# A change to a kernel

A Trainium2 kernel in raw Bass. Each change is traced through the code before it is run; then its result is given, and at the end why.

## The inputs

From the reference program:

~~~python
D_MODEL = 1024
BATCH = 1
SEQ = 256
DEPTH = 1
A_HEADS = 8
A_HEAD_DIM = 64
A_WIDTH = A_HEADS * A_HEAD_DIM
DILATED_PATTERNS = ((128, 1), (512, 4), (2048, 16))
BAND_BLOCK = 128
B_HEADS = 4
QK_NOPE_DIM = 128
QK_ROPE_DIM = 64
QK_HEAD_DIM = QK_NOPE_DIM + QK_ROPE_DIM
V_HEAD_DIM = 128
Q_LORA_RANK = 256
KV_LORA_RANK = 256
B_WIDTH = B_HEADS * V_HEAD_DIM
ROPE_THETA = 10000.0
Q_BLOCK = 128
MIX_WIDTH = A_WIDTH + B_WIDTH
IN_PROJ_WIDTH = 3 * A_WIDTH + Q_LORA_RANK + KV_LORA_RANK + QK_ROPE_DIM
NUM_BUCKETS = 32
MAX_DISTANCE = 2048
N_EXPERTS = 32
TOP_K = 4
D_FF = D_MODEL
SWIGLU_LIMIT = 7.0
SWIGLU_ALPHA = 1.702
EXPERT_BLOCK = 256
RMS_EPS = 1e-6
kernel_name = 'hybrid_dilated_mla_moe_block'
_drawn_inputs = setup_inputs
def setup_inputs(seed: int = 0) -> dict:
    key = jax.random.key(seed)
    ks = jax.random.split(key, 20)
    f32 = jnp.float32
    def nrm(k, shape, scale):
        return jax.random.normal(k, shape, f32) * scale
    def gain(k, shape):
        return 1.0 + 0.02 * jax.random.normal(k, shape, f32)
    L = DEPTH
    return {
        'x': nrm(ks[0], (BATCH, SEQ, D_MODEL), 1.0),
        'attn_norm_g': gain(ks[1], (L, D_MODEL)),
        'w_in': nrm(ks[2], (L, D_MODEL, IN_PROJ_WIDTH), D_MODEL ** -0.5),
        'a_q_norm_g': gain(ks[3], (L, A_HEAD_DIM)),
        'a_k_norm_g': gain(ks[4], (L, A_HEAD_DIM)),
        'rel_bias': nrm(ks[5], (NUM_BUCKETS, A_HEADS), 0.5),
        'q_a_norm_g': gain(ks[6], (L, Q_LORA_RANK)),
        'w_q_b': nrm(ks[7], (L, Q_LORA_RANK, B_HEADS * QK_HEAD_DIM), Q_LORA_RANK ** -0.5),
        'kv_a_norm_g': gain(ks[8], (L, KV_LORA_RANK)),
        'w_kv_b': nrm(ks[9], (L, KV_LORA_RANK, B_HEADS * (QK_NOPE_DIM + V_HEAD_DIM)), KV_LORA_RANK ** -0.5),
        'b_q_norm_g': gain(ks[10], (L, QK_HEAD_DIM)),
        'b_k_norm_g': gain(ks[11], (L, QK_HEAD_DIM)),
        'w_out': nrm(ks[12], (L, MIX_WIDTH, D_MODEL), MIX_WIDTH ** -0.5),
        'ffn_norm_g': gain(ks[13], (L, D_MODEL)),
        'router_w': nrm(ks[14], (L, D_MODEL, N_EXPERTS), D_MODEL ** -0.5),
        'router_b': nrm(ks[15], (L, N_EXPERTS), 0.01),
        'w_gate_up': nrm(ks[16], (L, N_EXPERTS, D_MODEL, 2 * D_FF), D_MODEL ** -0.5),
        'b_gate_up': nrm(ks[17], (L, N_EXPERTS, 2 * D_FF), 0.02),
        'w_down': nrm(ks[18], (L, N_EXPERTS, D_FF, D_MODEL), D_FF ** -0.5),
        'b_down': nrm(ks[19], (L, N_EXPERTS, D_MODEL), 0.02),
    }
def setup_inputs(seed=0):
    import zlib
    import numpy as np
    out = dict(_drawn_inputs(seed))
    spreads = {}
    factors = {'attn_norm_g': 3.108,
     'a_q_norm_g': 2.935,
     'a_k_norm_g': 6.662,
     'q_a_norm_g': 4.427,
     'b_q_norm_g': 3.984,
     'b_k_norm_g': 4.424,
     'b_gate_up': 5.194,
     'b_down': 21.341,
     'kv_a_norm_g': 3.209,
     'ffn_norm_g': 2.863,
     'router_b': 10.185}
    for name, (base, spread) in spreads.items():
        noise = np.random.default_rng([zlib.crc32(name.encode()), seed]).standard_normal(out[name].shape)
        drawn = base * np.exp(spread * noise) if base else spread * noise
        out[name] = jnp.asarray(drawn.astype(out[name].dtype))
    for name, factor in factors.items():
        out[name] = (out[name] * factor).astype(out[name].dtype)
    return out
~~~

## The kernel

This version passes the check below. Parts that the changes do not touch are left out, as marked.

~~~python
from contextlib import ExitStack
import numpy as np
# ... lines 3 to 8 stand in the diff
AX = mybir.AxisListType.X
P = 128
SEQ, D = 256, 1024
TT = SEQ // P
KD = D // P
HALF = 512
A_HEADS, A_DIM, A_WIDTH = 8, 64, 512
B_HEADS, NOPE, ROPE, V_DIM = 4, 128, 64, 128
QK_DIM = NOPE + ROPE
LORA = 256
# ... lines 19 to 21 left out
EXPERTS, TOP_K, FF = 32, 4, 1024
LIMIT, ALPHA = 7.0, 1.702
EPS = 1e-6
BUCKETS, MAX_DIST = 32, 2048
NEG = -1e30
LOW = -3e38
SLOT = 64
MAX_MORE = 16
# ... lines 30 to 36 stand in the diff
    before = np.triu(np.ones((P, P), np.float32), 1)
    ones = np.ones((P, P), np.float32)
    q, k = np.arange(P)[:, None], np.arange(P)[None, :]
    causal = np.concatenate([np.zeros((P, P)), np.where(k <= q, 0.0, NEG)], 1).astype(np.float32)
    inv = (np.float32(10000.0) ** (-np.arange(0, ROPE, 2, dtype=np.float32) / np.float32(ROPE))).astype(np.float32)
    ang = np.arange(SEQ, dtype=np.float32)[:, None] * inv[None, :]
    cos, sin = np.cos(ang).astype(np.float32), np.sin(ang).astype(np.float32)
    cc = np.concatenate([cos, cos], 1).reshape(TT, P, ROPE).transpose(1, 0, 2).reshape(P, TT * ROPE)
# ... lines 45 to 51 stand in the diff
    log_b = half + (np.log(df / half) / np.float32(np.log(MAX_DIST / half)) * half).astype(np.int32)
    bucket = np.where(d < half, np.maximum(d, 0), np.minimum(log_b, BUCKETS - 1))
    count = sum(((d >= 0) & (d <= w) & (d % r == 0)).astype(np.float32) for w, r in ((128, 1), (512, 4), (2048, 16)))
    onehot = (bucket[None, :] == np.arange(BUCKETS)[:, None]).astype(np.float32)
# ... lines 56 to 62 stand in the diff
        assert len(set(self.names)) == len(self.names)
    def at(self, name):
        return self.names.index(name) + 1
    def done(self, name, instruction):
        assert self.names[self.next] == name, (self.names[self.next], name)
        self.next += 1
        instruction.then_inc(self.sem, 1)
def layer_kernel(nc, x, attn_norm_g, w_in, a_q_norm_g, a_k_norm_g, rel_bias, q_a_norm_g, w_q_b, kv_a_norm_g,
                 w_kv_b, b_q_norm_g, b_k_norm_g, w_out, ffn_norm_g, router_w, router_b, w_gate_up, b_gate_up,
                 w_down, b_down, c_all, c_rel, out):
    with ExitStack() as ctx:
        def sb(name, shape, dt=F32):
            return ctx.enter_context(nc.sbuf_tensor(name, shape, dt))
        def sem(name):
            return ctx.enter_context(nc.semaphore(name))
        ring = sb("ring", [P, 2 * KD * 2 * FF])
        dring = sb("dring", [P, KD * D])
        GU = [ring[:, b * KD * 2 * FF:(b + 1) * KD * 2 * FF].rearrange("p (k n) -> p k n", k=KD) for b in range(2)]
# ... lines 81 to 90 stand in the diff
        gq_rope = sb("gq_rope", [P, ROPE])
        gk_rope = sb("gk_rope", [P, ROPE])
# ... lines 93 to 98 stand in the diff
        rs1 = short[:, 768:1024].rearrange("p (h r) -> p h r", h=B_HEADS)
# ... lines 100 to 102 left out
        slot_e = sb("slot_e", [1, SLOTS], I32)
        turns = sb("turns", [1, 2], I32)
        dram_bias = nc.dram_tensor("dram_bias", (A_HEADS, P, 384), F32)
        def cut(t, at, n):
            return t[:, at:at + n]
        c0 = 0
        ident = cut(ca, c0, P); c0 += P
        iota = cut(ca, c0, 64); c0 += 64
        before = cut(ca, c0, P); c0 += P
        ones = cut(ca, c0, P); c0 += P
        causal = cut(ca, c0, 2 * P); c0 += 2 * P
        cos2 = cut(ca, c0, TT * ROPE).rearrange("p (t r) -> p t r", t=TT); c0 += TT * ROPE
# ... lines 115 to 120 stand in the diff
        def chunks_of(g, chunks=NCHUNK, groups=GROUPS):
# ... lines 122 to 139 left out
        bias_a = tcut(A_HEADS * SEQ).rearrange("p (h t) -> p h t", h=A_HEADS)
# ... lines 141 to 160 left out
        s0 = 0
# ... lines 162 to 165 left out
        r_x, r_2 = scut(TT), scut(TT)
# ... lines 167 to 174 left out
        g_den = scut(TT)
# ... lines 176 to 182 stand in the diff
            r0 += n
            return rt[:, r0 - n:r0]
        pos = rcut(TT * EXPERTS).rearrange("p (t e) -> p t e", t=TT)
        gate = rcut(TT * EXPERTS).rearrange("p (t e) -> p t e", t=TT)
        slot_first = rcut(SLOTS)
        rel_pos = [rcut(TT) for _ in range(2)]
        slot_gate = [rcut(TT) for _ in range(2)]
        R = sqw
# ... lines 191 to 196 left out
        table_in = R[0:EXPERTS, 320:320 + 3 * MORE]
        tdist = R[0:EXPERTS, 400:400 + MORE]
# ... lines 199 to 212 stand in the diff
        y_banks = bank[4:8]
        y_acc = [y_banks[0:2], y_banks[2:4]]
        jobs = [("gA", "dve", "gA")]
# ... lines 216 to 237 left out
        jobs += [(f"hT{t}{g}", "dve", f"hT{t}{g}") for t, g in ((0, 0), (1, 0), (0, 1))]
# ... lines 239 to 249 stand in the diff
                     + ["pK0", "pK1"]
# ... lines 251 to 253 left out
                     + [f"{n}{t}" for t in range(2) for n in ("tnk", "trq", "trk", "tak")]
# ... lines 255 to 260 stand in the diff
                    + [f"{n}{t}" for t in range(2) for n in ("sumq", "rq", "sumk", "addk", "rk", "sumA", "rAq", "rAk", "nscale", "kpe", "kscale")]
                    + [f"{n}{t}" for t in range(2) for n in ("tnq", "taq")]
# ... lines 263 to 268 stand in the diff
                    + ["posr0", "pos0", "posr1", "pos1", "sel00", "sel01", "cnt", "x1", "x2", "x3"]
# ... lines 270 to 273 left out
        POOL = Steps(pool_steps,
# ... lines 275 to 306 stand in the diff
        @block.sync
        def _(sp):
            w_rows = w_in[0].rearrange("(k p) n -> p k n", p=P)
            w_out_rows = w_out[0].rearrange("(k p) n -> p k n", p=P)
            sp.dma_start(xs[:, 0, :], x[0, 0:P, :]).then_inc(ld["x0"], 16)
            sp.dma_start(ca[:, 0:P], c_all[:, 0:P]).then_inc(ld["ident"], 16)
            sp.dma_start(xs[:, 1, :], x[0, P:SEQ, :]).then_inc(ld["x1"], 16)
            for k in range(0, KD, KD // 2):
                sp.dma_start(w_c[:, k:k + KD // 2], w_rows[:, k:k + KD // 2, C_COL:C_COL + 512]).then_inc(ld[f"wC{2 * k // KD}"], 16)
            sp.dma_start(w_kpe, w_rows[:, :, KPE_COL:KPE_COL + ROPE]).then_inc(ld["wE"], 16)
            for k in range(0, KD, KD // 2):
                sp.dma_start(w_k[:, k:k + KD // 2], w_rows[:, k:k + KD // 2, 512:1024]).then_inc(ld[f"wK{2 * k // KD}"], 16)
            sp.dma_start(ca[:, P:], c_all[:, P:]).then_inc(ld["const"], 16)
# ... lines 320 to 323 left out
            sp.wait_ge(dve_steps, DVE.at("rel"))
            sp.dma_start(dram_bias[:, :, :], rel_rev.unsqueeze(1).to_broadcast([A_HEADS, P, 384])).then_inc(st_bias, 16)
            sp.dma_start(w_out_sb[0], w_out_rows[:, :, 0:HALF]).then_inc(ld["wout0"], 16)
            sp.wait_ge(st_bias, 16)
            sp.dma_start(bias_a, bass.AP(dram_bias, P - 1, [[384 - 1, P], [P * 384, A_HEADS], [1, SEQ]])).then_inc(ld["bias_a"], 16)
            sp.dma_start(w_out_sb[1], w_out_rows[:, :, HALF:D]).then_inc(ld["wout1"], 16)
# ... lines 330 to 384 left out
        def _(pe):
            def begin(name):
                n = job_at[name]
                if n >= 8:
                    _, engine, step = jobs[n - 8]
                    if engine == "dve":
                        pe.wait_ge(dve_steps, DVE.at(step))
                    else:
                        pe.wait_ge(act_steps, ACTS.at(step))
                return bank[n % 8]
# ... lines 395 to 521 left out
            def logits(t):
                b = begin(f"lg{t}")
                for k in range(KD):
                    if k % 4 == 0:
                        pe.wait_ge(dve_steps, DVE.at(f"hT{t}{k // 4}"))
# ... lines 527 to 538 left out
            pe.wait_ge(dve_steps, DVE.at("mask0"))
# ... lines 540 to 542 left out
            pe.wait_ge(dve_steps, DVE.at("mask1"))
            PE.done("rank1", nc.tensor.matmul(b[:, 0:EXPERTS], before, mask[:, 1, :], start=False, stop=True))
# ... lines 545 to 555 stand in the diff
                    for h in range(2):
                        last = nc.tensor.matmul(y_acc[t][h][:, :], GT[:, t * P:(t + 1) * P], y_sb[:, h, :],
# ... lines 558 to 629 stand in the diff
            def own(name):
                act.wait_ge(act_steps, ACTS.at(name))
            act.dma_start(gr_a[:, :], attn_norm_g[0].rearrange("(k p) -> k p", p=P)).then_inc(ld["g_attn"], 16)
            for at, g, n in ((0, ffn_norm_g, 8), (8, q_a_norm_g, 2), (10, kv_a_norm_g, 2)):
                act.dma_start(gr[at:at + n, :], g[0].rearrange("(k p) -> k p", p=P)).then_inc(ld["gains"], 16)
            for at, g in ((12, a_q_norm_g), (13, a_k_norm_g)):
                act.dma_start(gr[at:at + 1, :].rearrange("p (h n) -> p h n", h=2),
                              g[0:1, :].unsqueeze(1).to_broadcast([1, 2, A_DIM])).then_inc(ld["gains"], 16)
            for at, g in ((14, b_q_norm_g), (15, b_k_norm_g)):
                act.dma_start(gr[at:at + 1, :], g[0:1, 0:NOPE]).then_inc(ld["gains"], 16)
            act.dma_start(gq_rope[:, :], b_q_norm_g[0:1, NOPE:QK_DIM].to_broadcast([P, ROPE])).then_inc(ld["gains"], 16)
            act.dma_start(gk_rope[:, :], b_k_norm_g[0:1, NOPE:QK_DIM].to_broadcast([P, ROPE])).then_inc(ld["gains"], 16)
            act.dma_start(rel_tab, c_rel[:, :]).then_inc(ld["rel"], 16)
            act.dma_start(rel_sb, rel_bias[:, :]).then_inc(ld["rel"], 16)
            act.dma_start(router_bias[:, :], router_b[0:1, :].to_broadcast([P, EXPERTS])).then_inc(ld["small"], 16)
# ... lines 645 to 649 left out
            def scaled(name, o, n, r):
                act.wait_ge(pe_steps, PE.at(name))
                ACTS.done(name, nc.scalar.activation(o, bank[job_at[name] % 8][:, 0:n], ACT.Copy, scale=r))
            for t in range(TT):
# ... lines 654 to 657 left out
                for g, n in ((0, "sqc"), (1, "sqc_b")):
                    ACTS.done(f"{n}{t}", nc.scalar.activation(sq[:, 0:LORA], pr[:, t, C_COL + g * LORA:C_COL + (g + 1) * LORA], ACT.Square,
                                                              scale=float(LORA) ** -0.5, accum_out=r_c[:, t, g:g + 1]))
# ... lines 661 to 665 left out
            for t in range(TT):
# ... lines 667 to 681 left out
                if t:
                    act.wait_ge(dve_steps, DVE.at(f"sumA{t - 1}"))
                ACTS.done(f"sqa{t}", nc.scalar.activation(sq[:, 0:1024], pr[:, t, 0:1024], ACT.Square))
            scaled("pV0", pr[:, 0, 1024:1536], 512, r_x[:, 0:1])
            def copied(name, o, i):
                act.wait_ge(pe_steps, PE.at(name))
# ... lines 688 to 690 left out
            act.wait_ge(ld["bias_a"], 16)
# ... lines 692 to 697 left out
            for t in range(TT):
                act.wait_ge(dve_steps, DVE.at(f"max{t}"))
# ... lines 700 to 703 left out
            for g in range(0, 6, 2):
                copied(f"P1{g}", probT1[g], bank[job_at[f"P1{g}"] % 8][:, :])
# ... lines 706 to 714 stand in the diff
                ACTS.done(f"sq2_{t}{g}", nc.scalar.activation(hn[:, t, half], xs[:, t, half], ACT.Square, scale=float(D) ** -0.5,
                                                              accum_out=ss_2[:, t, g:g + 1]))
# ... lines 717 to 723 stand in the diff
            square(1, 1)
            normalise(1)
            for t in range(TT):
# ... lines 727 to 745 stand in the diff
                    last.then_inc(y_ready, 1)
        @block.vector
        def _(dve):
            V = nc.vector
            def own(name):
                dve.wait_ge(dve_steps, DVE.at(name))
            def ps(name, rows=P):
                dve.wait_ge(pe_steps, PE.at(name))
                return bank[job_at[name] % 8][0:rows, :]
# ... lines 755 to 765 left out
            for t in range(TT):
                dve.wait_ge(act_steps, ACTS.at(f"sqx{t}"))
# ... lines 768 to 843 left out
            def mean2(t):
                dve.wait_ge(act_steps, ACTS.at(f"sq2_{t}1"))
# ... lines 846 to 848 left out
            def logits(t):
                src = ps(f"lg{t}")
                dve.wait_ge(pool_steps, POOL.at(f"p2{t}"))
                DVE.done(f"lg{t}", V.scalar_tensor_tensor(lg[:, t, 0:EXPERTS], src[:, 0:EXPERTS], r_2[:, t:t + 1], router_bias[:, :],
                                                          ALU.mult, ALU.add))
            def choose(t):
# ... lines 855 to 859 left out
                own(f"top{t}")
# ... lines 861 to 870 stand in the diff
            mean2(0)
# ... lines 872 to 884 left out
            for t in range(TT):
                src = ps(f"rank{t}")
                DVE.done(f"posr{t}", V.scalar_tensor_tensor(pos[:, t, :], src[:, 0:EXPERTS], 1.0, mask[:, t, :], ALU.add, ALU.mult))
                own(f"posr{t}")
# ... lines 889 to 895 stand in the diff
            DVE.done("x1", V.tensor_scalar(extra[0:E], cnt[0:E], float(SLOT), None, ALU.is_gt))
# ... lines 897 to 900 left out
            for t in range(TT):
                dve.wait_ge(act_steps, ACTS.at(f"exp{t}"))
# ... lines 903 to 905 left out
                own(f"gden{t}")
# ... lines 907 to 913 stand in the diff
            DVE.done("tge", V.tensor_scalar(tlow, tdist, 0.0, None, ALU.is_ge))
# ... lines 915 to 917 left out
            own("tA")
# ... lines 919 to 925 stand in the diff
                    if engine == "act":
                        dve.wait_ge(act_steps, ACTS.at(step))
# ... lines 928 to 934 stand in the diff
            DVE.done("turns_less", V.tensor_scalar(turns[0:1, 1:2], pairs[0:1], float(EXPERTS // 2 - 1), None, ALU.add))
            DVE.done("turns", V.tensor_scalar(turns[0:1, 0:1], pairs[0:1], float(EXPERTS // 2), None, ALU.add))
            DVE.done("slots_e", V.tensor_copy(slot_e[0:1, EXPERTS:SLOTS], table[0:1, 2 * MORE:3 * MORE]))
            DVE.done("main_e", V.tensor_copy(slot_e[0:1, 0:EXPERTS], expert_id[0:1, :]))
# ... lines 939 to 960 stand in the diff
                    dve.wait_ge(gate_ready, n + 1)
                    dve.wait_ge(up_ready, n + 1)
# ... lines 963 to 971 stand in the diff
                    V.tensor_tensor(y_out[:, t, h * HALF:(h + 1) * HALF], y_acc[t][h][:, :], xs[:, t, h * HALF:(h + 1) * HALF],
                                    ALU.add).then_inc(out_ready, 1)
        @block.gpsimd
        def _(pool):
            G = nc.gpsimd
            def own(name):
                pool.wait_ge(pool_steps, POOL.at(name))
# ... lines 979 to 984 left out
            def root(name, r, n, made):
                pool.wait_ge(dve_steps, DVE.at(made))
                POOL.done(name, G.tensor_tensor(r, r, minus_half[:, :].to_broadcast([P, n]), ALU.pow))
# ... lines 988 to 994 left out
            pool.wait_ge(ld["gains"], 16 * GAIN_DMAS)
            for t in range(TT):
                k = k_rot[:, t, :]
                pool.wait_ge(act_steps, ACTS.at(f"pE{t}"))
# ... lines 999 to 1003 left out
            for t in range(TT):
                q = sq[:, 1024 + t * 512:1280 + t * 512].rearrange("p (h r) -> p h r", h=4)
                pool.wait_ge(act_steps, ACTS.at(f"qbb{t}"))
# ... lines 1007 to 1012 left out
                root(f"pq{t}", r_q[:, t, :], 4, f"rq{t}")
# ... lines 1014 to 1038 stand in the diff
    import numpy as _np
# ... lines 1040 to 1043 left out
    c_all, c_rel = constants()
# ... lines 1045 to 1056 left out
~~~

## The check

Each version is built for the chip and then run in the instruction-level simulator with its race detector on. The run must end, and the outputs must be finite and agree with the reference within bounds. A version can fail by a data race, a semaphore race, a deadlock, NaN or inf, wrong values, a read of memory that it has not written, or a refusal by the build. The simulator fills memory that was never written with NaN and refuses most reads of bytes that still belong to an earlier tile.

## Change 1, to the kernel above

~~~diff
--- before.py
+++ after.py
@@ -3,6 +3,7 @@
 import concourse.bass as bass
 from concourse import mybir
 F32 = mybir.dt.float32
+BF16 = mybir.dt.bfloat16
 I32 = mybir.dt.int32
 ALU = mybir.AluOpType
 ACT = mybir.ActivationFunctionType
@@ -30,7 +31,7 @@
 MORE = MAX_MORE + 2
 SLOTS = EXPERTS + MORE
 GAIN_DMAS = 9
-NCHUNK, DCHUNK = 8, 4
+NCHUNK, DCHUNK = 4, 2
 def constants():
     eye = np.eye(P, dtype=np.float32)
     iota = np.tile(np.arange(64, dtype=np.float32), (P, 1))
@@ -45,7 +46,8 @@
     ss = np.concatenate([-sin, sin], 1).reshape(TT, P, ROPE).transpose(1, 0, 2).reshape(P, TT * ROPE)
     row = np.arange(P, dtype=np.float32)[:, None]
     slot_expert = np.tile(np.arange(EXPERTS, dtype=np.float32), (P, 1))
-    c_all = np.concatenate([eye, iota, before, ones, causal, cc, ss, row, slot_expert], 1)
+    eye3 = np.tile(np.eye(EXPERTS, dtype=np.float32), (4, 1))
+    c_all = np.concatenate([eye, iota, before, ones, causal, cc, ss, row, slot_expert, eye3], 1)
     d = 255 - np.arange(384)
     df = np.maximum(d, 1).astype(np.float32)
     half = BUCKETS // 2
@@ -56,7 +58,7 @@
     lnc = np.where(count > 0, np.log(np.maximum(count, 1)), NEG).astype(np.float32)
     c_rel = np.concatenate([onehot, np.tile(lnc, (BUCKETS, 1))], 1)
     return np.ascontiguousarray(c_all, np.float32), np.ascontiguousarray(c_rel, np.float32)
-C_ALL_W = P + 64 + P + P + 2 * P + TT * ROPE * 2 + 1 + EXPERTS
+C_ALL_W = P + 64 + P + P + 2 * P + TT * ROPE * 2 + 1 + 2 * EXPERTS
 class Steps:
     def __init__(self, sem, names):
         self.sem, self.names, self.next = sem, list(names), 0
@@ -81,10 +83,10 @@
         DN = dring[:, :].rearrange("p (k n) -> p k n", k=KD)
         xs = sb("xs", [P, TT, D])
         hn = sb("hn", [P, TT, D])
-        mt = sb("mt", [P, 7040])
+        mt = sb("mt", [P, 7168])
         ca = sb("ca", [P, C_ALL_W])
-        st = sb("st", [P, 256])
-        rt = sb("rt", [P, 320])
+        st = sb("st", [P, 128])
+        rt = sb("rt", [P, 192])
         gains = sb("gains", [P, 24])
         gr_a = sb("gr_a", [8, P])
         gr = sb("gr", [16, P])
@@ -93,6 +95,8 @@
         router_bias = sb("router_bias", [P, EXPERTS])
         sqw = sb("sqw", [P, 1280])
         k_rot = sb("k_rot", [P, TT, ROPE])
+        ffn_gain_pk = sb("ffn_gain_pk", [P, KD])
+        onehot = sb("onehot", [P, 2, SLOT], BF16)
         short = sb("short", [P, KD * ROPE + 2 * B_HEADS * ROPE])
         w_kpe = short[:, 0:512].rearrange("p (k n) -> p k n", k=KD)
         rs0 = short[:, 512:768].rearrange("p (h r) -> p h r", h=B_HEADS)
@@ -115,6 +119,7 @@
         sin2 = cut(ca, c0, TT * ROPE).rearrange("p (t r) -> p t r", t=TT); c0 += TT * ROPE
         row_id = cut(ca, c0, 1); c0 += 1
         expert_id = cut(ca, c0, EXPERTS); c0 += EXPERTS
+        eye3 = cut(ca, c0, EXPERTS); c0 += EXPERTS
         assert c0 == C_ALL_W
         GROUPS = 4
         GROUP = KD * 2 * FF // GROUPS
@@ -176,7 +181,7 @@
         n_m1 = scut(TT)
         gain_a, gain_b = scut(1), scut(1)
         cnt, extra, cum = scut(1), scut(1), scut(1)
-        assert s0 <= 256
+        assert s0 <= 128
         r0 = 0
         def rcut(n):
             nonlocal r0
@@ -199,14 +204,15 @@
         tlow = R[0:EXPERTS, 440:440 + MORE]
         table = R[:, 480:480 + 3 * MORE]
         pairs = R[:, 560:561]
-        xeT = [mt[:, 0:512], mt[:, 512:1024]]
-        g_sb, u_sb, h_sb = mt[:, 1024:1536], mt[:, 1536:2048], mt[:, 2048:2560]
+        PAIR = 2 * SLOT
+        xeT = mt[:, 0:1024].rearrange("p (k j) -> p k j", k=KD)
+        g_sb, u_sb, s_sb = mt[:, 1024:1536], mt[:, 1536:2048], mt[:, 2048:2560]
         hT = mt[:, 2560:3072]
-        GT = mt[:, 4608:4864]
-        sel = [mt[:, 4096 + 128 * b:4224 + 128 * b].rearrange("p (t j) -> p t j", t=TT) for b in range(2)]
-        selG = mt[:, 4352:4608].rearrange("p (t b j) -> p t b j", t=TT, b=2)
-        onehot = [mt[:, 4864 + 64 * b:4928 + 64 * b] for b in range(2)]
-        b_gu = mt[:, 4992:7040]
+        sel = mt[:, 3072:3328].rearrange("p (t j) -> p t j", t=TT)
+        selG = mt[:, 3328:3584].rearrange("p (t j) -> p t j", t=TT)
+        GT = mt[:, 3584:3840]
+        bias_rest = mt[0:3 * EXPERTS, 4096:6144]
+        b_gu = mt[:, 6144:7168].bitcast(BF16)
         y_out = xs
         bank = [ctx.enter_context(nc.psum_tensor(f"bank{i}", [P, HALF], F32)) for i in range(8)]
         ps_gate, ps_up, ps_a, ps_b = bank[0:4]
@@ -239,11 +245,11 @@
         jobs += [("oP11", "dve", "oP11"), ("lg0", "dve", "lg0"), ("hT11", "dve", "hT11"), ("lg1", "dve", "lg1")]
         jobs += [("rank0", "dve", "posr0"), ("rank1", "dve", "posr1"), ("cnt", "dve", "cnt")]
         jobs += [("y_zero2", "", ""), ("y_zero3", "", "")]
-        jobs += [("gather0", "", ""), ("cum", "dve", "cum"), ("table", "dve", "table"), ("gateT", "", "")]
         job_at = {n: i for i, (n, _, _) in enumerate(jobs)}
         assert bank[job_at["y_zero2"] % 8] is y_banks[2]
+        cum_bank, gate_bank, table_bank = bank[0], bank[1], bank[0]
         pe_steps, dve_steps, act_steps, pool_steps = sem("pe_steps"), sem("dve_steps"), sem("act_steps"), sem("pool_steps")
-        PE = Steps(pe_steps, [n for n, _, _ in jobs if n not in ("y_zero2", "y_zero3", "gather0")])
+        PE = Steps(pe_steps, [n for n, _, _ in jobs if n not in ("y_zero2", "y_zero3")] + ["cum", "table", "gateT"])
         ACTS = Steps(act_steps,
                      ["sqx0", "sqx1"]
                      + [f"{n}{t}" for t in range(2) for n in ("pC", "pE", "sqc", "sqc_b", "sqe")]
@@ -255,6 +261,7 @@
                      + [f"e{t}{h}" for t in range(2) for h in range(12)] + ["pV1"]
                      + [f"P1{g}" for g in range(0, 6, 2)]
                      + [f"mT{t}{g}" for t in range(2) for g in range(2)]
+                     + ["bias_hi", "bias_mid1", "bias_mid2", "bias_low"]
                      + ["sq2_00", "sq2_10", "sq2_01", "hn0", "sq2_11", "hn1", "exp0", "exp1"])
         DVE = Steps(dve_steps,
                     ["gA", "xT00", "xT01", "xT10", "xT11", "rx0", "rx1", "rc0", "rc1", "gB", "ga", "gb", "cT0", "cT1", "rel"]
@@ -263,6 +270,7 @@
                     + [x for n, (t, hs) in heads_of.items() if t == 0 for x in [f"{n}{h}" for h in hs]] + ["max0"]
                     + [x for n, (t, hs) in heads_of.items() if t == 1 for x in [f"{n}{h}" for h in hs]] + ["max1"]
                     + ["rden0", "P00", "P01", "P02", "vA0", "vB0", "rden1", "P11", "P13", "P15", "vA1", "vB1"]
+                    + ["bias_rest1", "bias_rest2"]
                     + ["oP00", "oP10", "oP01", "r20", "hT00", "hT10", "hT01", "oP11", "r21", "low", "low4", "first0", "lg0", "hT11"]
                     + [f"{n}0" for n in ("max8_", "top", "nm1_", "rep", "mask")] + ["lg1"]
                     + [f"{n}1" for n in ("max8_", "top", "nm1_", "rep", "mask")]
@@ -275,32 +283,31 @@
                      ["half", "px0", "px1", "pc0", "pc1"]
                      + [f"{n}{t}" for t in range(2) for n in ("gk", "kc", "ks1", "ks2", "kadd")]
                      + [f"{n}{t}" for t in range(2) for n in ("gq", "qc", "qs1", "qs2", "qadd", "pq", "pk", "pa")]
-                     + ["zero_y", "zero_b", "zero_G", "onehot0", "p20", "p21"])
+                     + ["zero_y", "p20", "p21", "zero_G"])
         ld = {n: sem("ld_" + n) for n in ("x0", "x1", "g_attn", "gains", "ident", "const", "wC0", "wC1", "wE", "wK0", "wK1", "wQ", "wV", "lora", "rel", "small", "wout0", "wout1",
-                                          "bias_a", "b_gu", "b_dn")}
+                                          "bias_a", "b_gu", "b_dn", "gain_pk")}
         st_bias = sem("st_bias")
         st_out = sem("st_out")
         gu_loaded = [[sem(f"gu_loaded{b}{c}") for c in range(NCHUNK)] for b in range(2)]
         dn_loaded = [sem(f"dn_loaded{c}") for c in range(DCHUNK)]
         gu_used, dn_used = sem("gu_used"), sem("dn_used")
-        select_steps, sel_ready = sem("select_steps"), sem("sel_ready")
+        select_steps, sel_ready, onehot_ready = sem("select_steps"), sem("sel_ready"), sem("onehot_ready")
         xet_done, xet_ready = sem("xet_done"), sem("xet_ready")
         gt_done, gt_ready = sem("gt_done"), sem("gt_ready")
         gate_ready, up_ready, upgate_ready = sem("gate_ready"), sem("up_ready"), sem("upgate_ready")
         sig_ready, h_ready = sem("sig_ready"), sem("h_ready")
         t_done, hT_ready = sem("t_done"), sem("hT_ready")
         y_ready, y_final, out_ready = sem("y_ready"), sem("y_final"), sem("out_ready")
-        SEL_OPS = 3
+        SEL_OPS = 4
         def fill(t, c):
             return t[:, c * (KD // NCHUNK):(c + 1) * (KD // NCHUNK), :]
         def gu_dram(e, c):
-            rows = D // NCHUNK
             w = w_gate_up[e] if isinstance(e, int) else w_gate_up[bass.ds(e, 1)].rearrange("a d f -> (a d) f")
-            return w[c * rows:(c + 1) * rows, :].rearrange("(k p) f -> p k f", p=P)
+            return w.rearrange("(p k) f -> p k f", k=KD)[:, c * (KD // NCHUNK):(c + 1) * (KD // NCHUNK), :]
         def dn_dram(e, c):
             rows = FF // DCHUNK
             w = w_down[e] if isinstance(e, int) else w_down[bass.ds(e, 1)].rearrange("a d f -> (a d) f")
-            return w[c * rows:(c + 1) * rows, :].rearrange("(k p) f -> p k f", p=P)
+            return w[c * rows:(c + 1) * rows, :].rearrange("(p k) f -> p k f", p=P)
         def dn_fill(c):
             return DN[:, c * (KD // DCHUNK):(c + 1) * (KD // DCHUNK), :]
         block = ctx.enter_context(nc.Block())
@@ -545,11 +552,11 @@
             b = begin("cnt")
             nc.tensor.matmul(b[0:EXPERTS, 0:1], mask[:, 0, :], ones[:, 0:1], start=True, stop=False)
             PE.done("cnt", nc.tensor.matmul(b[0:EXPERTS, 0:1], mask[:, 1, :], ones[:, 0:1], start=False, stop=True))
-            def gather(b, ps, blocks=range(KD)):
+            def gather(blocks=range(KD)):
                 for k in blocks:
+                    o = (ps_a if k < KD // 2 else ps_b)[:, (k % 4) * PAIR:(k % 4 + 1) * PAIR]
                     for t in range(TT):
-                        last = nc.tensor.matmul(ps[:, k * SLOT:(k + 1) * SLOT], hn[:, t, k * P:(k + 1) * P], sel[b][:, t, :],
-                                                start=t == 0, stop=t == TT - 1)
+                        last = nc.tensor.matmul(o, hn[:, t, k * P:(k + 1) * P], sel[:, t, :], start=t == 0, stop=t == TT - 1)
                 return last
             def scatter(stop):
                 for t in range(TT):
@@ -558,72 +565,72 @@
                                                 start=False, stop=stop, skip_group_check=True)
                         if stop:
                             last.then_inc(y_final, 1)
-            slot0 = begin("gather0")
+            def add_bias(b):
+                for u, ps in enumerate((ps_gate, ps_up)):
+                    for h in range(2):
+                        nc.tensor.matmul(ps[64 * h:64 * h + 64, :], onehot[0:3 * EXPERTS, b, :],
+                                         b_gu[0:3 * EXPERTS, u * FF + h * HALF:u * FF + (h + 1) * HALF], start=False, stop=False)
             pe.wait_ge(dve_steps, DVE.at("sel01"))
             pe.wait_ge(act_steps, ACTS.at("hn1"))
-            gather(0, slot0, range(0, 2))
-            b = begin("cum")
+            gather(range(0, 2))
             pe.wait_ge(dve_steps, DVE.at("x3"))
-            PE.done("cum", nc.tensor.matmul(b[0:EXPERTS, 0:1], before[0:EXPERTS, 0:EXPERTS], extra[0:EXPERTS, :], start=True, stop=True))
-            gather(0, slot0, range(2, 5))
-            b = begin("table")
+            PE.done("cum", nc.tensor.matmul(cum_bank[0:EXPERTS, 0:1], before[0:EXPERTS, 0:EXPERTS], extra[0:EXPERTS, :], start=True, stop=True))
+            gather(range(2, 5))
             pe.wait_ge(dve_steps, DVE.at("tE"))
-            PE.done("table", nc.tensor.matmul(b[:, 0:3 * MORE], ones[0:EXPERTS, :], table_in, start=True, stop=True))
-            b = begin("gateT")
-            for t in range(TT):
-                last = nc.tensor.transpose(b[0:EXPERTS, t * P:(t + 1) * P], gate[:, t, :], ident)
+            PE.done("table", nc.tensor.matmul(table_bank[:, 0:3 * MORE], ones[0:EXPERTS, :], table_in, start=True, stop=True))
+            for t in range(TT):
+                last = nc.tensor.transpose(gate_bank[0:EXPERTS, t * P:(t + 1) * P], gate[:, t, :], ident)
             PE.done("gateT", last)
-            gather(0, slot0, range(5, KD)).then_inc(xet_done, 1)
+            gather(range(5, KD)).then_inc(xet_done, 1)
             pe.wait_ge(dve_steps, DVE.at("turns"))
             pe.wait_ge(ld["b_dn"], 16)
-            pe.wait_ge(pool_steps, POOL.at("onehot0"))
-            pe.wait_ge(ld["b_gu"], 16)
+            pe.wait_ge(act_steps, ACTS.at("bias_low"))
+            pe.wait_ge(y_ready, 1)
             n_turns = pe.value_load(turns[0:1, 0:1], min_val=EXPERTS // 2, max_val=(EXPERTS + MAX_MORE) // 2)
             with pe.Fori(0, n_turns) as i:
+                pe.wait_ge(xet_ready, i + 1)
                 for b in range(2):
                     n = i * 2 + b
-                    pe.wait_ge(xet_ready, n + 1)
                     for c in range(NCHUNK):
                         pe.wait_ge(gu_loaded[b][c], (i + 1) * 16)
                         for k in range(c * KD // NCHUNK, (c + 1) * KD // NCHUNK):
                             for u, ps in enumerate((ps_gate, ps_up)):
                                 for h in range(2):
-                                    last = nc.tensor.matmul(ps[64 * h:64 * h + 64, :], xeT[b][:, k * SLOT:(k + 1) * SLOT],
+                                    last = nc.tensor.matmul(ps[64 * h:64 * h + 64, :], xeT[:, k, b * SLOT:(b + 1) * SLOT],
                                                             GU[b][:, k, u * FF + h * HALF:u * FF + (h + 1) * HALF],
                                                             start=k == 0, stop=k == KD - 1)
                         last.then_inc(gu_used, 1)
                         if c == NCHUNK // 2 - 1:
-                            for u, ps in enumerate((ps_gate, ps_up)):
-                                for h in range(2):
-                                    nc.tensor.matmul(ps[64 * h:64 * h + 64, :], onehot[b], b_gu[:, u * FF + h * HALF:u * FF + (h + 1) * HALF],
-                                                     start=False, stop=False)
-                        if c == NCHUNK // 2 - 1 and b == 0:
-                            pe.wait_ge(y_ready, n + 1)
-                            scatter(False)
-                        if c == NCHUNK // 2 - 1 and b == 1:
-                            for t in range(TT):
-                                last = nc.tensor.transpose(ps_b[:, t * P:(t + 1) * P], selG[:, t].rearrange("p b j -> p (b j)"), ident)
-                            last.then_inc(gt_done, 1)
-                    pe.wait_ge(y_ready, n + 1)
-                    pe.wait_ge(sel_ready, n + 1)
-                    gather(1 - b, ps_a).then_inc(xet_done, 1)
+                            pe.wait_ge(onehot_ready, n + 1)
+                            add_bias(b)
+                    if b == 0:
+                        pe.wait_ge(y_ready, n + 1)
+                        scatter(False)
+                        for t in range(TT):
+                            last = nc.tensor.transpose(ps_b[:, t * P:(t + 1) * P], selG[:, t, :], ident)
+                        last.then_inc(gt_done, 1)
+                    else:
+                        pe.wait_ge(y_ready, n + 1)
+                        pe.wait_ge(gt_ready, i + 1)
+                        pe.wait_ge(sel_ready, i + 1)
+                        gather().then_inc(xet_done, 1)
                     pe.wait_ge(h_ready, n + 1)
-                    if b == 1:
-                        pe.wait_ge(gt_ready, i + 1)
                     for c in range(4):
-                        last = nc.tensor.transpose(ps_b[:, c * P:(c + 1) * P], h_sb[:, c * P:(c + 1) * P], ident)
+                        last = nc.tensor.transpose(ps_gate[:, c * P:(c + 1) * P], g_sb[:, c * P:(c + 1) * P], ident)
                     last.then_inc(t_done, 1)
                     pe.wait_ge(hT_ready, n + 1)
-                    pe.wait_ge(xet_ready, n + 2)
+                    if b == 1:
+                        pe.wait_ge(xet_ready, i + 2)
                     for c in range(DCHUNK):
                         pe.wait_ge(dn_loaded[c], (n + 1) * 16)
-                        for k in range(c * KD // DCHUNK, (c + 1) * KD // DCHUNK):
-                            o = (k % 4) * P + (k // 4) * SLOT
+                        for k in range(4):
+                            o = k * P + c * SLOT
                             for h in range(2):
-                                last = nc.tensor.matmul(ps_a[64 * h:64 * h + 64, :], hT[:, o:o + SLOT], DN[:, k, h * HALF:(h + 1) * HALF],
-                                                        start=k == 0, stop=k == KD - 1)
+                                last = nc.tensor.matmul(ps_a[64 * h:64 * h + 64, :], hT[:, o:o + SLOT], DN[:, c * 4 + k, h * HALF:(h + 1) * HALF],
+                                                        start=c == 0 and k == 0, stop=c == DCHUNK - 1 and k == 3)
                         last.then_inc(dn_used, 1)
             pe.wait_ge(y_ready, n_turns * 2 + 1)
+            pe.wait_ge(gt_ready, n_turns)
             scatter(True)
         @block.scalar
         def _(act):
@@ -706,9 +713,22 @@
             for t in range(TT):
                 for g in range(2):
                     copied(f"mT{t}{g}", mixT[:, 4 * g:4 * g + 4, t * P:(t + 1) * P], of(f"mT{t}{g}"))
-            act.wait_ge(pool_steps, POOL.at("zero_b"))
-            act.dma_start(b_gu[0:EXPERTS, :], b_gate_up[0]).then_inc(ld["b_gu"], 16)
+            act.wait_ge(pe_steps, PE.at("mT11"))
+            act.wait_ge(pool_steps, POOL.at("zero_y"))
+            for q in range(3):
+                act.dma_start(bias_rest[q * EXPERTS:(q + 1) * EXPERTS, :], b_gate_up[0]).then_inc(ld["b_gu"], 16)
             act.dma_start(short[0:EXPERTS, :], b_down[0]).then_inc(ld["b_dn"], 16)
+            act.dma_start(ffn_gain_pk[:, :], ffn_norm_g[0].rearrange("(p k) -> p k", k=KD)).then_inc(ld["gain_pk"], 16)
+            def bias_part(name, q0, q1):
+                rows = slice(q0 * EXPERTS, q1 * EXPERTS)
+                ACTS.done(name, nc.scalar.activation(b_gu[rows, :], bias_rest[rows, :], ACT.Copy))
+            act.wait_ge(ld["b_gu"], 48)
+            bias_part("bias_hi", 0, 3)
+            act.wait_ge(dve_steps, DVE.at("bias_rest1"))
+            bias_part("bias_mid1", 1, 2)
+            bias_part("bias_mid2", 2, 3)
+            act.wait_ge(dve_steps, DVE.at("bias_rest2"))
+            bias_part("bias_low", 2, 3)
             def square(t, g):
                 act.wait_ge(dve_steps, DVE.at(f"oP{t}{g}"))
                 half = slice(g * HALF, (g + 1) * HALF)
@@ -717,7 +737,8 @@
             def normalise(t):
                 own(f"sq2_{t}1")
                 act.wait_ge(pool_steps, POOL.at(f"p2{t}"))
-                ACTS.done(f"hn{t}", nc.scalar.activation(hn[:, t, :], xs[:, t, :], ACT.Copy, scale=r_2[:, t:t + 1]))
+                ACTS.done(f"hn{t}", nc.scalar.activation(hn[:, t, :].rearrange("p (k q) -> p k q", k=KD), xs[:, t, :].rearrange("p (q k) -> p k q", k=KD),
+                                                         ACT.Copy, scale=r_2[:, t:t + 1]))
             for t, g in ((0, 0), (1, 0), (0, 1)):
                 square(t, g)
             normalise(0)
@@ -727,19 +748,20 @@
                 act.wait_ge(dve_steps, DVE.at(f"nm1_{t}"))
                 ACTS.done(f"exp{t}", nc.scalar.activation(ex[:, t, :], lg[:, t, 0:EXPERTS], ACT.Exp, bias=n_m1[:, t:t + 1]))
             act.wait_ge(pe_steps, PE.at("gateT"))
-            nc.scalar.activation(GT[0:EXPERTS, :], bank[job_at["gateT"] % 8][0:EXPERTS, 0:SEQ], ACT.Copy).then_inc(y_ready, 1)
+            act.wait_ge(pool_steps, POOL.at("zero_G"))
+            nc.scalar.activation(GT[0:EXPERTS, :], gate_bank[0:EXPERTS, 0:SEQ], ACT.Copy).then_inc(y_ready, 1)
             act.wait_ge(dve_steps, DVE.at("turns"))
             n_turns = act.value_load(turns[0:1, 0:1], min_val=EXPERTS // 2, max_val=(EXPERTS + MAX_MORE) // 2)
             with act.Fori(0, n_turns) as i:
                 for b in range(2):
                     n = i * 2 + b
-                    if b == 1:
+                    act.wait_ge(gate_ready, n + 1)
+                    nc.scalar.activation(s_sb, g_sb, ACT.Sigmoid, scale=ALPHA).then_inc(sig_ready, 1)
+                    act.wait_ge(t_done, n + 1)
+                    nc.scalar.activation(hT, ps_gate[:, :], ACT.Copy).then_inc(hT_ready, 1)
+                    if b == 0:
                         act.wait_ge(gt_done, i + 1)
                         nc.scalar.activation(GT, ps_b[:, 0:SEQ], ACT.Copy).then_inc(gt_ready, 1)
-                    act.wait_ge(gate_ready, n + 1)
-                    nc.scalar.activation(h_sb, g_sb, ACT.Sigmoid, scale=ALPHA).then_inc(sig_ready, 1)
-                    act.wait_ge(t_done, n + 1)
-                    nc.scalar.activation(hT, ps_b[:, :], ACT.Copy).then_inc(hT_ready, 1)
                     act.wait_ge(dn_used, (n + 1) * DCHUNK)
                     for h in range(2):
                         last = nc.scalar.activation(y_sb[64 * b:64 * b + 64, h, :], ps_a[64 * h:64 * h + 64, :], ACT.Copy)
@@ -861,10 +883,18 @@
                 DVE.done(f"rep{t}", V.match_replace(rep[:, t, 0:36], top4[:, t, :], lg[:, t, 0:36], -LOW))
                 own(f"rep{t}")
                 DVE.done(f"mask{t}", V.tensor_tensor(mask[:, t, :], rep[:, t, 0:EXPERTS], lg[:, t, 0:EXPERTS], ALU.not_equal))
-            ffn_gain = gains[:, 8:16].unsqueeze(2).to_broadcast([P, KD, SLOT])
-            def take_tokens(b, ps):
-                V.tensor_tensor(xeT[b].rearrange("p (k j) -> p k j", k=KD), ps[:, :].rearrange("p (k j) -> p k j", k=KD),
-                                ffn_gain, ALU.mult).then_inc(xet_ready, 1)
+            def take_tokens():
+                for k0, ps in ((0, ps_a), (4, ps_b)):
+                    last = V.tensor_tensor(xeT[:, k0:k0 + 4, :], ps[:, :].rearrange("p (k j) -> p k j", k=4),
+                                           ffn_gain_pk[:, k0:k0 + 4].unsqueeze(2).to_broadcast([P, 4, PAIR]), ALU.mult)
+                last.then_inc(xet_ready, 1)
+            def bias_minus(name, q0, q1):
+                rows = slice(q0 * EXPERTS, q1 * EXPERTS)
+                DVE.done(name, V.tensor_tensor(bias_rest[rows, :], bias_rest[rows, :], b_gu[rows, :], ALU.subtract))
+            dve.wait_ge(act_steps, ACTS.at("bias_hi"))
+            bias_minus("bias_rest1", 0, 3)
+            dve.wait_ge(act_steps, ACTS.at("bias_mid2"))
+            bias_minus("bias_rest2", 2, 3)
             residual(0, 0)
             residual(1, 0)
             residual(0, 1)
@@ -889,7 +919,9 @@
                 DVE.done(f"pos{t}", V.tensor_scalar(pos[:, t, :], pos[:, t, :], -1.0, None, ALU.add))
             own("pos1")
             for t in range(TT):
-                DVE.done(f"sel0{t}", V.tensor_scalar(sel[0][:, t, :], iota, pos[:, t, 0:1], None, ALU.is_equal))
+                for b in range(2):
+                    last = V.tensor_scalar(sel[:, t, b * SLOT:(b + 1) * SLOT], iota, pos[:, t, b:b + 1], None, ALU.is_equal)
+                DVE.done(f"sel0{t}", last)
             E = EXPERTS
             DVE.done("cnt", V.tensor_copy(cnt[0:E], ps("cnt", E)[:, 0:1]))
             own("cnt")
@@ -907,7 +939,8 @@
                 DVE.done(f"grd{t}", V.reciprocal(g_den[:, t:t + 1], g_den[:, t:t + 1]))
                 own(f"grd{t}")
                 DVE.done(f"gate{t}", V.tensor_scalar(gate[:, t, :], ex[:, t, :], g_den[:, t:t + 1], None, ALU.mult))
-            DVE.done("cum", V.tensor_copy(cum[0:E], ps("cum", E)[:, 0:1]))
+            dve.wait_ge(pe_steps, PE.at("cum"))
+            DVE.done("cum", V.tensor_copy(cum[0:E], cum_bank[0:E, 0:1]))
             own("cum")
             DVE.done("td", V.tensor_scalar(tdist, iota[0:E, 0:MORE], cum[0:E], None, ALU.subtract))
             own("td")
@@ -919,7 +952,10 @@
             DVE.done("tR", V.scalar_tensor_tensor(table_in[:, MORE:2 * MORE], tdist, 1.0, table_in[:, 0:MORE], ALU.add, ALU.mult))
             DVE.done("tE", V.tensor_scalar(table_in[:, 2 * MORE:3 * MORE], table_in[:, 0:MORE], row_id[0:E], None, ALU.mult))
             for t in range(TT):
-                DVE.done(f"selG{t}", V.tensor_scalar(selG[:, t, 0, :], iota, pos[:, t, 0:1], gate[:, t, 0:1], ALU.is_equal, ALU.mult))
+                for b in range(2):
+                    last = V.tensor_scalar(selG[:, t, b * SLOT:(b + 1) * SLOT], iota, pos[:, t, b:b + 1], gate[:, t, b:b + 1],
+                                           ALU.is_equal, ALU.mult)
+                DVE.done(f"selG{t}", last)
             for n in range(4):
                 if n >= 2:
                     _, engine, step = jobs[job_at[f"y_zero{n}"] - 8]
@@ -928,7 +964,8 @@
                     else:
                         own(step)
                 DVE.done(f"y_zero{n}", V.memset(y_banks[n][:, :], 0.0))
-            DVE.done("table", V.tensor_copy(table, ps("table")[:, 0:3 * MORE]))
+            dve.wait_ge(pe_steps, PE.at("table"))
+            DVE.done("table", V.tensor_copy(table, table_bank[:, 0:3 * MORE]))
             own("table")
             DVE.done("pairsum", V.tensor_reduce(pairs[0:1], table[0:1, 0:MORE].rearrange("p (s two) -> p two s", two=2)[:, 0, :], AX, ALU.add))
             own("pairsum")
@@ -939,22 +976,20 @@
             DVE.done("first_m", V.tensor_scalar(slot_first[:, EXPERTS:SLOTS], table[:, 0:MORE], -8.0 * SLOT, 8.0 * SLOT, ALU.mult, ALU.add))
             own("first_m")
             DVE.done("first", V.scalar_tensor_tensor(slot_first[:, EXPERTS:SLOTS], table[:, MORE:2 * MORE], float(SLOT), slot_first[:, EXPERTS:SLOTS], ALU.mult, ALU.add))
-            def select(b, steps, pair_read=None):
-                dve.wait_ge(select_steps, steps)
-                if pair_read is not None:
-                    dve.wait_ge(gt_done, pair_read)
+            def select():
                 for t in range(TT):
-                    V.tensor_scalar(sel[b][:, t, :], iota, rel_pos[b][:, t:t + 1], None, ALU.is_equal)
-                    last = V.tensor_scalar(selG[:, t, b, :], iota, rel_pos[b][:, t:t + 1], slot_gate[b][:, t:t + 1],
-                                           ALU.is_equal, ALU.mult)
+                    for b in range(2):
+                        V.tensor_scalar(sel[:, t, b * SLOT:(b + 1) * SLOT], iota, rel_pos[b][:, t:t + 1], None, ALU.is_equal)
+                        last = V.tensor_scalar(selG[:, t, b * SLOT:(b + 1) * SLOT], iota, rel_pos[b][:, t:t + 1], slot_gate[b][:, t:t + 1],
+                                               ALU.is_equal, ALU.mult)
                 last.then_inc(sel_ready, 1)
             dve.wait_ge(xet_done, 1)
-            take_tokens(0, bank[job_at["gather0"] % 8])
+            dve.wait_ge(ld["gain_pk"], 16)
+            take_tokens()
             n_turns = dve.value_load(turns[0:1, 0:1], min_val=EXPERTS // 2, max_val=(EXPERTS + MAX_MORE) // 2)
             with dve.Fori(0, n_turns) as i:
                 for b in range(2):
                     n = i * 2 + b
-                    select(1 - b, (n + 1) * SEL_OPS, pair_read=i + 1 if b == 1 else None)
                     dve.wait_ge(gu_used, (n + 1) * NCHUNK)
                     V.tensor_scalar(g_sb, ps_gate[:, :], LIMIT, None, ALU.min).then_inc(gate_ready, 1)
                     V.tensor_scalar(u_sb, ps_up[:, :], LIMIT, -LIMIT, ALU.min, ALU.max).then_inc(up_ready, 1)
@@ -963,9 +998,15 @@
                     V.scalar_tensor_tensor(u_sb, u_sb, 1.0, g_sb, ALU.add, ALU.mult).then_inc(upgate_ready, 1)
                     dve.wait_ge(upgate_ready, n + 1)
                     dve.wait_ge(sig_ready, n + 1)
-                    V.tensor_tensor(h_sb, h_sb, u_sb, ALU.mult).then_inc(h_ready, 1)
-                    dve.wait_ge(xet_done, n + 2)
-                    take_tokens(1 - b, ps_a)
+                    V.tensor_tensor(g_sb.rearrange("p (c q) -> p c q", c=4), s_sb.rearrange("p (q c) -> p c q", c=4),
+                                    u_sb.rearrange("p (q c) -> p c q", c=4), ALU.mult).then_inc(h_ready, 1)
+                    if b == 0:
+                        dve.wait_ge(select_steps, (i + 1) * SEL_OPS)
+                        dve.wait_ge(gt_done, i + 1)
+                        select()
+                    else:
+                        dve.wait_ge(xet_done, i + 2)
+                        take_tokens()
             for t in range(TT):
                 for h in range(2):
                     dve.wait_ge(y_final, 2 * t + h + 1)
@@ -1014,25 +1055,30 @@
                 root(f"pk{t}", r_k[:, t, :], 4, f"rk{t}")
                 root(f"pa{t}", r_a[:, t, :], 16, f"rAk{t}")
             POOL.done("zero_y", G.memset(short[:, :], 0.0))
-            pool.wait_ge(pe_steps, PE.at("mT11"))
-            POOL.done("zero_b", G.memset(b_gu, 0.0))
+            for b in range(2):
+                G.tensor_copy(onehot[:, b, :], eye3[:, b:b + 1].to_broadcast([P, SLOT])).then_inc(onehot_ready, 1)
+            for t in range(TT):
+                root(f"p2{t}", r_2[:, t:t + 1], 1, f"r2{t}")
+            pool.wait_ge(pe_steps, PE.at("oP11"))
             POOL.done("zero_G", G.memset(GT, 0.0))
-            POOL.done("onehot0", G.tensor_copy(onehot[0], ident[:, 0:1].to_broadcast([P, SLOT])))
-            for t in range(TT):
-                root(f"p2{t}", r_2[:, t:t + 1], 1, f"r2{t}")
+            def slot_expert(n):
+                return pool.value_load(slot_e[0:1, bass.ds(n, 1)], min_val=0, max_val=EXPERTS - 1)
             def select(b, n):
-                e = pool.value_load(slot_e[0:1, bass.ds(n, 1)], min_val=0, max_val=EXPERTS - 1)
+                e = slot_expert(n)
                 first = slot_first[:, bass.ds(n, 1)]
                 G.tensor_tensor(rel_pos[b].unsqueeze(2), pos[:, :, bass.ds(e, 1)], first.unsqueeze(1).to_broadcast([P, TT, 1]),
                                 ALU.subtract).then_inc(select_steps, 1)
                 G.tensor_copy(slot_gate[b].unsqueeze(2), gate[:, :, bass.ds(e, 1)]).then_inc(select_steps, 1)
-                G.tensor_copy(onehot[b], ident[:, bass.ds(e, 1)].to_broadcast([P, SLOT])).then_inc(select_steps, 1)
             pool.wait_ge(dve_steps, DVE.at("first"))
             n_turns = pool.value_load(turns[0:1, 0:1], min_val=EXPERTS // 2, max_val=(EXPERTS + MAX_MORE) // 2)
             with pool.Fori(0, n_turns) as i:
+                pool.wait_ge(xet_done, i + 1)
                 for b in range(2):
-                    pool.wait_ge(xet_done, i * 2 + b + 1)
-                    select(1 - b, i * 2 + b + 1)
+                    select(b, i * 2 + (b + 2))
+                for b in range(2):
+                    e = slot_expert(i * 2 + (b + 2))
+                    pool.wait_ge(gu_used, i * (2 * NCHUNK) + (b + 1) * NCHUNK)
+                    G.tensor_copy(onehot[:, b, :], eye3[:, bass.ds(e, 1)].to_broadcast([P, SLOT])).then_inc(onehot_ready, 1)
 _INS = ['x', 'attn_norm_g', 'w_in', 'a_q_norm_g', 'a_k_norm_g', 'rel_bias', 'q_a_norm_g', 'w_q_b', 'kv_a_norm_g', 'w_kv_b',
         'b_q_norm_g', 'b_k_norm_g', 'w_out', 'ffn_norm_g', 'router_w', 'router_b', 'w_gate_up', 'b_gate_up', 'w_down', 'b_down']
 def kernel(**inputs):
~~~

### Trace

1. The diff in order:
- `BF16` is added, and `NCHUNK, DCHUNK` go from 8, 4 to 4, 2.
- `c_all` gains `eye3`, 32 columns wide.
- `mt` grows to 7168; `st` shrinks to 128 and `rt` to 192. `ffn_gain_pk` and `onehot` are new.
- The `mt` layout is redone: a pair-wide `xeT`, `sel`, `selG`, `GT`, `bias_rest`, and `b_gu` as bf16.
- Four jobs leave the rotation, three of them for fixed banks 0 and 1, while gather uses banks 2 and 3.
- Step lists, semaphores, `SEL_OPS` and the DRAM row order change.
- The PE, ACT, DVE and Pool loops become pair-based.

2. Space. The deltas in bytes per partition are `mt` +512, `ca` +128, `st` -512, `rt` -512, gain +32 and onehot +256, a net of -96. For `rt`, 64+64+50+4+4 = 186 ≤ 192. The `st` cuts are partly left out, so `assert s0 <= 128` cannot be summed. `C_ALL_W` and `c0` both gain 32. Semaphores fall, because ten chunk semaphores go and two come.

3. Do the fixed banks hit live data? `y_zero2` is asserted to be on bank 6, so counting back gives cnt 5, rank1 4, rank0 3, lg1 2, hT11 1, lg0 0. Gather writes banks 2 and 3 after `DVE.at("sel01")`, which follows the reads lg1 and posr0. `cum` in bank 0 and `gateT` in bank 1 follow DVE lg0 and hT11, both earlier than sel01. `table` reuses bank 0 after tE, and tE follows the DVE read `cum`. The gate values are listed before tE as well. PE later writes bank 0 after "turns" (table read), and bank 1 after `pe.wait_ge(y_ready, 1)`, which is ACT's copy out of `gate_bank`. All of these are ordered.

4. Bias split. Three DMAs to one semaphore are waited with 48, their total. `bias_hi` writes bf16 rows 0:96; DVE waits for it and subtracts. mid1 and mid2 round rows 32:96 after `bias_rest1`. DVE `bias_rest2` waits `bias_mid2` and touches rows 64:96, and `bias_low` waits for that. The rows hold hi, mid and low, and their sum is the bias to about fp32. Starts 0, 32 and 64 are aligned, and both DVE inputs start on the same partition. The order in each step list matches the code, and the two engines alternate without a cycle: ACT needs PE mT11 and Pool `zero_y`, neither of which waits for these steps in the printed lines.

5. Is the landing region free? `bias_rest` starts at column 4096. The earlier version wrote 4608:7040 after PE mT11, but 4096:4608 only from DVE later. The placement of `mixT` and the other temporaries is left out, so 4096:4608 cannot be confirmed. The new `GT` at 3584 is cleared only after `PE.at("oP11")`, which guards any oP operand there. `sel` at 3072 is written after posr, hence after oP11.

6. Row order. `hn` holds at `k*128+q` the value `xs[q*8+k]`. `gu_dram` with `(p k)` puts row q*8+k at GU[q,k], and the gain DMA uses the same split. The router path uses its own transposes of the residual and the old `gains`. For down, the product writes column c*128+q from q*4+c. The transpose gives hT[q, k*128+half*64+j] = feature half*512+q*4+k. `dn_dram` chunk c loads c*512+p*4+k into DN[:,4c+k], and the matmul reads `o = k * P + c * SLOT`. The indices agree.

7. Turn 0, b=0 (n=0). PE waits xet_ready 1. Chunks 0 and 1 cover k 0..3, then onehot_ready 1 and the bias (K=96, bf16 on both sides, start=False inside the open group). Chunks 2 and 3 follow, with gu_used 4. y_ready 1 lets scatter read GT, and the pre-loop wait on `b_dn` lets it read `y_sb`; transposes then go into ps_b, whose reader was `take_tokens` (xet_ready). DVE does min, gate_ready, u, then h into g_sb after sig_ready and upgate_ready, so neither reader of old g_sb remains. PE transposes into ps_gate after h_ready, past DVE's bank read. ACT copies hT, then GT after gt_done 1, and scatter precedes that increment. Down fills ps_a with dn_used 2; ACT then copies and y_ready is 2.

8. Turn 0, b=1 (n=1). PE starts ps_gate after hT_ready 1. It uses onehot_ready 2, gives gu_used 8, then waits y_ready 2 (ps_a read), gt_ready 1 (ps_b read) and sel_ready 1. Gather makes xet_done 2. DVE raises h_ready 2 before waiting xet_done 2, so there is no circle. PE then waits xet_ready 2 before down overwrites ps_a. y_ready becomes 3, and turn 1 waits for exactly 3 before its scatter.

9. Selection. Pool waits xet_done i+1 and makes four increments, matching `SEL_OPS = 4`. DVE waits (i+1)*4 and gt_done i+1, so PE has finished with old sel and selG. Is `rel_pos` rewritten while DVE reads it? Turn 1's Pool needs xet_done 2, which PE raises after sel_ready 1, which follows DVE's reads. This closes.

10. Onehot. Could Pool overwrite it under PE? It waits i*8+4 or i*8+8 on gu_used; the bias matmuls are issued before the fourth chunk's last matmul, and the Trainium skill's tensor engine page says matmuls complete in program order. PE's next waits, 3 and 4, match the increments. The first two copies read `eye3`, whose constant load wait lies in lines left out; Pool's rotary work before it also needs constants from that DMA.

11. Middle turn 8 loads slots 18 and 19. In the last possible turn, i=23, the slots are 48 and 49, inside SLOTS=50. An unused slot has first = 512, so nothing matches. The final scatter waits y_ready 2T+1 and gt_ready T; both are reached.

12. Accumulator banks are zeroed before "turns", with start=False after. GT rows 32:128 are zeroed by `zero_G`, which ACT waits for before its write, and PE gets that through y_ready. `ffn_gain_pk` has its own wait before the first `take_tokens`.

13. SP's weight loop and `chunks_of` are left out; both are parameterised by the chunk counts where visible, and `GROUPS = 4` equals the new NCHUNK.

14. Weighing. No printed line shows a fault. The riskiest new access is the gather into ps_a and ps_b at b=1, closed by the y_ready, gt_ready and sel_ready waits just before it. The residue is the unseen tenant of mt 4096:4608 and the `st` total. The forecast is a pass.

Verdict before the run: it passes the check (chance of passing: 80 in 100).

### Result

The version passed the check. It also gave the right result on a Trainium2 chip.

## Why change 1 passed

A near version failed with a data race:

~~~text
PsumBankConflict: PSUM bank conflict (core 0): PE WRITE(bank1) and the earlier Activation READ(bank1) both use PSUM bank 1, partitions 0-31, and nothing orders them: the earlier instruction is Activation instruction #103 and engine PE is only synchronized with Activation instructions through #102.
Prior Instruction I-1329 : ACT Activation wait:S[pool_steps]>=35 out=[dt.float32@mt_set+3584:[[7168, 32], [1, 256]]] in=[dt.float32@bank1_set:[[512, 32], [1, 256]], 0, 1, 0] func=ActivationFunctionType.Copy  update:S[y_ready]++1
[cut]
~~~

From that version to this one:

~~~diff
--- before.py
+++ after.py
@@ -586,4 +586,5 @@
             pe.wait_ge(ld["b_dn"], 16)
             pe.wait_ge(act_steps, ACTS.at("bias_low"))
+            pe.wait_ge(y_ready, 1)
             n_turns = pe.value_load(turns[0:1, 0:1], min_val=EXPERTS // 2, max_val=(EXPERTS + MAX_MORE) // 2)
             with pe.Fori(0, n_turns) as i:
~~~

The easiest break is bank 1 just before the loop. PE transposes the gates into `gate_bank`, which is `bank[1]`, and ACT copies it to `GT` with `.then_inc(y_ready, 1)`. Bank 1 is also `ps_up`, and PE writes it in chunk 0 of turn 0. The first `pe.wait_ge(y_ready, n + 1)` inside the loop comes only after all four chunks. The pre-loop waits on `turns`, `b_dn` and `bias_low` do not cover that copy either: it is ACT's last work before its loop, later than `bias_low` and the exps.

The line that closes this is `pe.wait_ge(y_ready, 1)` before `pe.value_load`. It is the only line the near version lacks. The message names the ACT read of `bank1_set` into `mt_set+3584`, with update `y_ready`, and says PE is ordered only through Activation #102 while the copy is #103. The PE write is likely the first `ps_up` matmul.

In the kernel before the change, `gateT` took rotation bank 3, which is `ps_b`. Its first write in the loop came behind `pe.wait_ge(y_ready, n + 1)`. The move to bank 1 made the earlier wait necessary.

The deciding rule is in the message and in the Trainium skill's PSUM page: two engines on one bank and quadrant must be ordered. That page makes an overlap a hardware error; the near version on a chip is not run.

The trace in hindsight. The forecast was right. Step 3 decided it: it put `gateT` in bank 1 and closed the later PE write with `pe.wait_ge(y_ready, 1)`, the one line whose removal gave the conflict. Step 14 ranked the gather at b=1 as the riskiest access instead; its three waits do hold. Steps 2, 5, 10 and 13 left open the `st` total, the tenant of `mt` 4096:4608, the constant load ahead of `eye3`, and the weight loop. Those lines are left out; the build, the race-checked run and the correct chip result settle them for this version.

To carry over. When a change moves a PSUM result out of a bank rotation into a bank that a loop writes, find that bank's first write in the loop and check that a wait on the result's reader stands before it. A wait on the same semaphore later in the first trip does not protect that write.
